# A change to a kernel

A Trainium2 kernel in raw Bass. Each change is traced through the code before it is run; then its result is given, and at the end why.

## The inputs

From the reference program:

~~~python
D_MODEL = 1024
BATCH = 1
SEQ = 256
DEPTH = 1
GRID_W = 64
CTX_LEN = 256
HEAD_DIM = 64
ROPE_THETA = 10000.0
NORM_EPS = 1e-6
F32 = jnp.float32
A_HEADS = 4
A_QK = HEAD_DIM
A_V = 2 * HEAD_DIM
A_QBLOCK = 128
B_HEADS = 4
B_DK = HEAD_DIM // 2
B_DV = HEAD_DIM
B_GATE_RANK = 16
B_GATE_TAU = 16.0
B_CHUNK = 64
C_HEADS = 4
C_DH = HEAD_DIM
NA_ROWS = 8
NA_COLS = 16
A_WIDTH = A_HEADS * A_V
B_WIDTH = B_HEADS * B_DV
C_WIDTH = C_HEADS * C_DH
MIX_WIDTH = A_WIDTH + B_WIDTH + C_WIDTH
IN_SIZES = (A_HEADS * 2 * A_QK, A_HEADS * 2 * A_QK, A_WIDTH,
            B_HEADS * B_DK, B_HEADS * B_DK, B_WIDTH, B_WIDTH, 2 * B_GATE_RANK,
            C_WIDTH, C_WIDTH, C_WIDTH)
IN_WIDTH = sum(IN_SIZES)
N_GROUPS = 4
EXPERTS_PER_GROUP = 8
N_EXPERTS = N_GROUPS * EXPERTS_PER_GROUP
TOP_K = 2
EXPERT_HIDDEN = 512
MOE_BLOCK = 128
DEPTH_2 = 2
CHUNK = 64
Q_BLOCK = 128
EPS = 1e-6
A_HEADS_2 = 8
A_NOPE = 64
A_ROPE = 32
A_VDIM = 64
A_QLORA = 256
A_KVLORA = 128
B_DIM = 64
POOL_CH = 64
def setup_inputs(seed=0):
    out = dict(first_inputs(seed))
    for name, value in second_inputs(seed + 1).items():
        if name != "x":
            out[name + "_2"] = value
    return out
def setup_inputs(seed=0):
    import zlib
    import numpy as np
    out = dict(_drawn_inputs(seed))
    spreads = {}
    factors = {'diff_sub_g': 3.909,
     'gla_b_decay': 3.305,
     'gla_norm_g': 5.83,
     'na_rel_bias': 50.343,
     'b_router_group': 7.248,
     'b_router_expert': 3.128,
     'q_norm_g_2': 3.09,
     'kv_norm_g_2': 3.105,
     'b_group_2': 8.0,
     'b_expert_2': 2.843,
     'final_g_2': 21.352,
     'pool_scale_2': 3.116}
    for name, (base, spread) in spreads.items():
        noise = np.random.default_rng([zlib.crc32(name.encode()), seed]).standard_normal(out[name].shape)
        drawn = base * np.exp(spread * noise) if base else spread * noise
        out[name] = jnp.asarray(drawn.astype(out[name].dtype))
    for name, factor in factors.items():
        out[name] = (out[name] * factor).astype(out[name].dtype)
    return out
~~~

## The kernel

This version passes the check below. Parts that the changes do not touch are left out, as marked.

~~~python
from contextlib import ExitStack
import numpy as np
import concourse.bass as bass
from concourse import mybir
F32 = mybir.dt.float32
I32 = mybir.dt.int32
ALU = mybir.AluOpType
ACT = mybir.ActivationFunctionType
AX = mybir.AxisListType.X
P = 128
D = 1024
KD = D // P
S = 256
NT = S // P
SLOT = 2048
HOME = 12
RING = 18
MORE = 3
ROUND = 6
UP = 4
TURN = RING // ROUND
NE = 32
NG = 4
EG = NE // NG
GRID = 64
GROUP = 4
W = 32
# ... lines 28 to 34 stand in the diff
def offsets(cols):
    at, out = 0, {}
    for name, n in cols.items():
        out[name] = (at, n)
        at += n
    return out, at
def rope_table(n_tokens, dim, positions):
    inv = np.float32(10000.0) ** (-np.arange(16, dtype=np.float32) / np.float32(16))
    cos, sin = [], []
    for pos in positions:
        ang = pos.astype(np.float32)[:, None] * inv.astype(np.float32)
        cos += [np.cos(ang), np.cos(ang)]
        sin += [-np.sin(ang), np.sin(ang)]
    cos, sin = (np.concatenate(x, axis=1).astype(np.float32) for x in (cos, sin))
    tile = lambda t: t.reshape(n_tokens // P, P, dim).transpose(1, 0, 2).reshape(P, -1)
    return tile(cos), tile(sin)
def shape_constants():
    r = np.arange(P)
    t = np.arange(S)
    c = {
        "ident": np.eye(P),
# ... lines 56 to 62 stand in the diff
        "step1": np.broadcast_to(2 * np.arange(8) + 1, (P, 8)),
        "step2": np.broadcast_to(np.arange(8) + 1, (P, 8)),
    }
    cos, sin = rope_table(S, 64, [t // GRID, t % GRID])
    q = r % GRID
    start = np.clip(q - 8, 0, GRID - 16)
    k = np.arange(GRID)
    inside = (k[None, :] >= start[:, None]) & (k[None, :] < start[:, None] + 16)
    s32, t32 = r[:, None] % 32, np.arange(32)[None, :]
    c1 = {
        "rope_cos": cos, "rope_sin": sin, "nb_mask": np.where(inside, 0.0, -BIG),
        "mask_fwd": t32 >= s32, "mask_bwd": s32 >= t32,
    }
    cos, sin = rope_table(S, 32, [t])
    pool = np.zeros((4, S, S))
    for g, w in enumerate((2, 4, 8, 16)):
        for tt in range(S):
            lo = max(0, tt - w + 1)
            pool[g, lo:tt + 1, tt] = np.float32(1.0) / np.float32(min(tt + 1, w))
            pool[g, tt, tt] -= 1.0
    pool = pool.reshape(4, 2, P, S).transpose(2, 0, 1, 3).reshape(P, -1)
    c2 = {
        "rope_cos": cos, "rope_sin": sin,
        "chunk_mask": np.where(r[None, :] // 64 <= r[:, None] // 64, 0.0, -BIG),
        "strict_mask": np.where(r[None, :] < r[:, None], 0.0, -BIG),
        "pool": pool,
    }
    pack = lambda d, cols: np.concatenate([np.asarray(d[n], np.float32).reshape(P, -1) for n in cols], axis=1)
    return {"const0": pack(c, CONST_COLS), "const1": pack(c1, CONST1_COLS), "const2": pack(c2, CONST2_COLS)}
# ... lines 92 to 118 left out
sumsq mean sqrt_done xn x_T xT_v xT_s unit_mm unit_v unit_s rot_tile zero_done
# ... lines 120 to 126 left out
const2 params2 written scale lam lam_sums lam_exp router_w zero_tile ranked w_cur """.split()
# ... lines 128 to 137 left out
        self.sems, self.n = sems, {name: 0 for name in sems}
# ... lines 139 to 147 left out
        self.sems = plan.sems
# ... lines 149 to 165 left out
        self.sems, self.n, self.pos = sems, {"piece_used": 0, "up_used": 0, "down_used": 0}, 0
# ... lines 167 to 200 left out
def hybrid_kernel(nc, ins, out):
    first_pieces, second_pieces = straight_pieces()
    row_places, n_rows = offsets(ROWS)
    c0, n_c0 = offsets(CONST_COLS)
    c1, n_c1 = offsets(CONST1_COLS)
    c2, n_c2 = offsets(CONST2_COLS)
    with ExitStack() as ctx:
        def sb(name, cols, dt=F32, rows=P):
            return ctx.enter_context(nc.sbuf_tensor(name, [rows, cols], dt))[:, :]
        sems = {name: ctx.enter_context(nc.semaphore(name)) for name in SEMS}
# ... lines 211 to 220 left out
        C0 = {n: const0[:, a:a + w] for n, (a, w) in c0.items()}
        ident, ones, tri = C0["ident"], C0["ones"], C0["tri"]
        small = sb("small", 400)
        modT = small[:, 0:96].rearrange("p (j i) -> p j i", i=2)
        scaleT = small[:, 96:120].rearrange("p (n k) -> p n k", k=KD)
# ... lines 226 to 231 left out
        gain_pk = cols[:, 64:80].rearrange("p (l k) -> p l k", k=KD)
        norm2_pk, scale_pk, shift_pk = cols[:, 40:48], cols[:, 48:56], cols[:, 56:64].unsqueeze(2)
        psum = ctx.enter_context(nc.psum_tensor("psum", [P, 8, 512], F32))
        ps = [psum[:, b, :] for b in range(8)]
# ... lines 236 to 240 left out
        hTf = area(KD * 2 * S)
# ... lines 242 to 258 left out
        more = [arena[:, 16896 + SLOT * n:16896 + SLOT * n + SLOT] for n in range(MORE)]
        hT = hTf.rearrange("p (k n) -> p k n", k=KD)
        h2T = cxf.rearrange("p (k n) -> p k n", k=KD)
# ... lines 262 to 270 left out
        mixT = mixf.rearrange("p (k n) -> p k n", k=KD)
# ... lines 272 to 296 left out
        silu_sb, hid, hidT = work[:, 800:928], work[:, 928:1056], work[:, 1056:1184]
        y_sb = work[:, 1440:1952]
        gate_y = work[:, 1696:1952]
        raw = work[:, 1952:2464]
        got = work[:, 2464:2976]
        junk, junk2, cq_tmp = work[:, 2048:3072], psum[:, 4:6, :].rearrange("p b n -> p (b n)"), mixf[:, 0:256]
        router_w = arena[:, 15360:15648].rearrange("p (k n) -> p k n", k=KD)
        rt = arena[:, 15648:16896]
        ranks = rt[:, 1104:1104 + 4 * (NE + GROUP)].rearrange("p (r e) -> p r e", e=NE + GROUP)
        chosen = rt[:, 128:192].rearrange("p (t e) -> p t e", t=NT)
        lg = rt[:, 192:272].rearrange("p (t n) -> p t n", t=NT)
        lg5 = lg.rearrange("p t (r e) -> p t r e", e=EG)
        first5 = rt[:, 0:80].rearrange("p (t r e) -> p t r e", t=NT, e=EG)
        top5, mark5 = (rt[:, a:a + 10].rearrange("p (t r) -> p t r", t=NT) for a in (80, 90))
        top4, mark4 = (rt[:, a:a + 8].rearrange("p (t r) -> p t r", t=NT) for a in (100, 108))
        second4, rest4 = (rt[:, a:a + 64].rearrange("p (t g e) -> p t g e", t=NT, e=EG) for a in (272, 336))
        r4 = rt[:, 480:480 + 8 * 6].rearrange("p (n t g) -> p n t g", t=NT, g=NG)
        r1 = rt[:, 544:544 + 2 * 16].rearrange("p (n t) -> p n t", t=NT)
        extra_f = rt[0:1, 664:696]
# ... lines 316 to 321 stand in the diff
        gates_dram = [bias_dram[GRID * 28 * P + D * i:GRID * 28 * P + D * i + D] for i in range(4)]
        res_tmp = arena[:, 18432:19456]
        def lie(start, n):
            return arena[:, start:start + n]
        const2 = lie(4096, n_c2)
        C2 = {n: const2[:, a:a + w] for n, (a, w) in c2.items()}
        low = 4096 + n_c2
        cq = lie(low, 832).rearrange("p (t n) -> p t n", t=NT)
        pool_u = lie(low + 832, 512).rearrange("p (t n) -> p t n", t=NT)
        bqT = lie(low + 1344, 512).rearrange("p (h n) -> p h n", h=2)
        bkT = lie(low + 1856, 512).rearrange("p (h n) -> p h n", h=2)
        bv = lie(low + 2368, 512).rearrange("p (t n) -> p t n", t=NT)
        pool_dT = lie(low + 2880, 512).rearrange("p (c n) -> p c n", c=2)
        pool_w = lie(low + 3392, 128).rearrange("p (c n) -> p c n", c=2)
        st_z = lie(low + 3520, 1536).rearrange("p (m n) -> p m n", m=2)
        rot2a = lie(low + 5056, 256).rearrange("p (h n) -> p h n", h=8)
        rot2b = lie(low + 5312, 256).rearrange("p (h n) -> p h n", h=8)
        key_rot = lie(low + 5568, 64).rearrange("p (t n) -> p t n", t=NT)
        st_e = lie(14336, 1536).rearrange("p (m n) -> p m n", m=2)
# ... lines 341 to 366 left out
        def w_cols(slot, width):
            return piece_at(slot, KD * width).rearrange("p (k n) -> p k n", k=KD)
# ... lines 369 to 457 left out
        def attention_pe(pe, at, kinds, between=None, fill=None):
            items = items_of(kinds)
            def scores(i):
# ... lines 461 to 463 left out
                for m in range(2):
                    if kind == "mla":
                        q, k = q2T[0:96, 2 * g + m, P * t:P * t + P], k2T[0:96, 2 * g + m, 0:P * (t + 1)]
                    else:
                        k_all = knT if kind == "na" else kaT
                        r = slice(64 * m, 64 * m + 64)
# ... lines 470 to 472 left out
            def turns(i):
# ... lines 474 to 478 left out
                for m in range(1 if kind == "diff" else 2):
                    bank = turned_of(kind, i, m)
                    for c in range(keys_of(kind, t) // P):
                        mm = pe.transpose(bank[:, P * c:P * c + P], pr_of(kind)[:, i % 2, m, P * c:P * c + P], ident)
# ... lines 483 to 521 left out
        def attention_act(act, at, kinds, between=None):
# ... lines 523 to 535 left out
            def copies(i):
# ... lines 537 to 542 left out
                for m in range(1 if kind == "diff" else 2):
                    bank = turned_of(kind, i, m)
                    ins_ = act.activation(prT_of(kind)[:, group % 2, m, 0:c, P * t:P * t + P],
                                          bank[:, 0:P * c].rearrange("p (c n) -> p c n", c=c), ACT.Copy)
# ... lines 547 to 558 left out
        def attention_dve(dve, at, link, kinds, between=None):
            items = items_of(kinds)
            scale = {"na": 1.0, "diff": 0.125, "mla": 96.0 ** -0.5}
            def maxima(i):
# ... lines 563 to 568 left out
                if kind == "mla":
                    z = score_of(kind, i)[:, :, n - P:n]
                    link(dve.tensor_tensor(z, z,
                                           C2["chunk_mask"].unsqueeze(1).broadcast_to([P, 2, P]), ALU.add))
# ... lines 573 to 626 left out
        def residual_dve(dve, at, link, bank, done, gate=None, quarters=False, first=None):
            if done == "out_mm":
                at(done, 3)
            for t in range(NT):
# ... lines 631 to 637 left out
                if done == "out_mm" and t == NT - 1:
                    for n in range(2):
                        if n:
                            dve.wait_ge(*at(done))
                        half, src = slice(512 * n, 512 * n + 512), ps[bank + 2 * t + n]
# ... lines 643 to 655 left out
        def root_ahead_act(act):
            act.activation(cols[:, 88:89], ones[:, 0:1], ACT.Sqrt)
# ... lines 658 to 706 left out
        def norm_dve(dve, at, link, scale, shift, by_partition=False):
            rstd_dve(dve, at, link)
            for t in range(NT):
                dst, src = xn[:, t, :], X[:, t, :]
                if by_partition:
                    dst = dst.rearrange("q (k p) -> q k p", k=KD)
                    src = src.rearrange("q (p k) -> q k p", k=KD)
                dve.tensor_scalar(dst, src, rstd[:, t:t + 1], None, ALU.mult).then_inc(sems["xn"], 1)
            turned_dve(dve, at, scale, shift)
        def turned_dve(dve, at, scale, shift):
            for b in range(2):
                dve.wait_ge(*at.plus("x_T", b + 1))
                for k in (2 * b, 2 * b + 1):
                    src = ps[4 + b][:, S * (k % 2):S * (k % 2) + S]
                    if shift is None:
                        ins_ = dve.tensor_scalar(h2T[:, k, :], src, scale[:, k:k + 1], None, ALU.mult)
                    else:
                        ins_ = dve.tensor_scalar(h2T[:, k, :], src, scale[:, k:k + 1], shift[:, k, 0:1], ALU.mult, ALU.add)
                ins_.then_inc(sems["xT_v"], 1)
            at("x_T", 4)
# ... lines 727 to 729 left out
        def turned_act(act, at, scale, shift):
            for b in range(2, 4):
                act.wait_ge(*at.plus("x_T", b + 1))
                for k in (2 * b, 2 * b + 1):
                    src = ps[4 + b][:, S * (k % 2):S * (k % 2) + S]
                    ins_ = act.activation(h2T[:, k, :], src, ACT.Identity, scale=scale[:, k:k + 1],
                                          bias=0.0 if shift is None else shift[:, k, 0:1])
                ins_.then_inc(sems["xT_s"], 1)
            at("x_T", 4)
        def clear_pe(pe, at, adds):
            pe.wait_ge(*at("zero_tile"))
            at("resid", adds - NT)
            for t in range(NT):
                pe.wait_ge(*at("resid"))
                for b in range(2 * t, 2 * t + 2):
                    pe.matmul(ps[b], zeros, X[:, t, 0:512], start=True, stop=True)
        def idle_pe(pe, n, bank=6):
            for _ in range(n):
                pe.matmul(ps[bank], ident, const0[:, 0:512], start=True, stop=True)
        def idle_sum_pe(pe, n):
            for _ in range(n):
                pe.matmul(ps[0], zeros, const0[:, 0:512], start=False, stop=True, skip_group_check=True)
        def norm_pe(pe, at, idle):
            for t in range(NT):
                pe.wait_ge(*at("xn"))
                for b in range(4):
                    for k in (2 * b, 2 * b + 1):
                        o = S * (k % 2) + P * t
                        mm = pe.transpose(ps[4 + b][:, o:o + P], xn[:, t, P * k:P * k + P], ident)
                    if t == NT - 1:
                        mm.then_inc(sems["x_T"], 1)
            idle(1)
            pe.wait_ge(*at("xT_v", 2))
            pe.wait_ge(*at("xT_s", 2))
        def final_dve(dve, at, link):
            rstd_dve(dve, at, link)
# ... lines 766 to 775 stand in the diff
            r = ps[5][:, 0:3 * NE].rearrange("p (n e) -> p n e", e=NE)
            pe.matmul(r[:, 0, :], tri, chosen[:, 0, :], start=True, stop=True)
            pe.matmul(r[:, 1, :], tri, chosen[:, 1, :], start=True, stop=False)
            pe.matmul(r[:, 1, :], ones, chosen[:, 0, :], start=False, stop=True)
            for t in range(NT):
                mm = pe.matmul(r[:, 2, :], ones, chosen[:, t, :], start=(t == 0), stop=(t == 1))
# ... lines 782 to 787 stand in the diff
            act.activation(r1[:, 6, :], r1[:, 6, :], ACT.Exp).then_inc(sems["lg_exp"], 1)
        def route_dve(dve, at, link, which):
            def first_of(x, rows_, top, mark, where):
                wide = [P, NT, rows_, EG]
                flat = where.rearrange("p t r e -> p (t r e)")
                link(dve.tensor_reduce(top, x, AX, ALU.max))
                link(dve.tensor_tensor(where, x, top.unsqueeze(3).broadcast_to(wide), ALU.is_equal))
                link(dve.scalar_tensor_tensor(flat, flat, -16.0, C0["iota8"][:, 0:NT * rows_ * EG], ALU.mult, ALU.add))
                link(dve.tensor_reduce(mark, where, AX, ALU.min))
# ... lines 797 to 804 stand in the diff
            first_of(lg5, 1 + NG, top5, mark5, first5)
            link(dve.scalar_tensor_tensor(rest4, first5[:, :, 1:, :], -BIG, lg5[:, :, 1:, :], ALU.mult, ALU.add))
            first_of(rest4, NG, top4, mark4, second4)
            link(dve.tensor_tensor(rest4, first5[:, :, 1:, :], second4, ALU.add))
            dve.tensor_tensor(chosen.rearrange("p t (g e) -> p t g e", g=NG), rest4, group_marks(), ALU.mult)\
                .then_inc(sems["route"], 1)
            dve.tensor_tensor(r4[:, 1, :, :], lg[:, :, 0:NG], top5[:, :, 0:1].broadcast_to([P, NT, NG]), ALU.subtract)\
                .then_inc(sems["lg"], 1)
            dve.tensor_tensor(r4[:, 2, :, :], top5[:, :, 1:], first5[:, :, 0, 0:NG], ALU.mult)
            link(dve.tensor_tensor(r4[:, 3, :, :], top4, first5[:, :, 0, 0:NG], ALU.mult))
            link(dve.tensor_reduce(r1[:, 3:6:2, :], r4[:, 2:4, :, :], AX, ALU.add))
            dve.tensor_tensor(r1[:, 6, :], r1[:, 5, :], r1[:, 3, :], ALU.subtract).then_inc(sems["lg"], 1)
            dve.wait_ge(*at("route"))
            dve.wait_ge(*at("rank_mm"))
            r = ps[5][:, 0:3 * NE].rearrange("p (n e) -> p n e", e=NE)
            link(dve.scalar_tensor_tensor(chosen, r[:, 0:NT, :], 1.0, chosen, ALU.add, ALU.mult))
            if which == 1:
                link(dve.tensor_scalar(ranks[:, 0:NT, 0:NE], chosen, -1.0, None, ALU.add))
            else:
                for t in range(NT):
                    ins_ = dve.tensor_scalar(woven(ranks[:, t, 0:NE]), chosen[:, t, :].rearrange("p (g b e) -> p g b e", g=NG, b=NG),
                                             -1.0, None, ALU.add)
                link(ins_)
        def woven(x):
            return x.rearrange("p (b g e) -> p g b e", b=NG, g=NG)
        def group_marks():
            return first5[:, :, 0, 0:NG].unsqueeze(3).broadcast_to([P, NT, NG, EG])
        def route_gates_dve(dve, at, link, which):
            wide = lambda x: x.unsqueeze(2).unsqueeze(3).broadcast_to([P, NT, NG, EG])
# ... lines 834 to 843 left out
            if which == 1:
                link(dve.tensor_tensor(ranks[:, NT:, 0:NE].rearrange("p t (g e) -> p t g e", g=NG), rest4, group_marks(),
                                       ALU.mult))
            else:
                for t in range(NT):
                    ins_ = dve.tensor_tensor(woven(ranks[:, NT + t, 0:NE]), rest4[:, t].rearrange("p g (b e) -> p g b e", e=2),
                                             first5[:, t, 0, 0:NG].unsqueeze(2).unsqueeze(3).broadcast_to([P, NG, NG, 2]), ALU.mult)
                link(ins_)
        def extra_rounds_dve(dve, at, link, which):
            r = ps[5][:, 0:3 * NE].rearrange("p (n e) -> p n e", e=NE)
            at_once = experts_of(which)
            link(dve.tensor_scalar(extra_f, r[0:1, 2, :], 1.0 / W, None, ALU.mult))
            link(dve.tensor_tensor(extra_cmp, extra_f.unsqueeze(2).broadcast_to([1, NE, 8]),
                                   C0["step2"][0:1, :].unsqueeze(1).broadcast_to([1, NE, 8]), ALU.is_gt))
            link(dve.tensor_reduce(extra_f, extra_cmp, AX, ALU.add))
            if which == 1:
                dve.tensor_copy(extra[:, NE:NE + 1], extra_f[:, 0:1])
                link(dve.tensor_copy(extra[:, 0:NE], extra_f))
            else:
                link(dve.tensor_reduce(extra_m.rearrange("p (b g) -> p g b", b=NG),
                                       extra_f.rearrange("p (g b e) -> p g b e", g=NG, b=NG), AX, ALU.max))
                link(dve.tensor_copy(extra[:, 0:NE // at_once], extra_m[:, 0:NE // at_once]))
# ... lines 866 to 868 left out
        def next_extra(eng, name, own):
            place = slice(own, own + 1) if isinstance(own, int) else bass.ds(own, 1)
# ... lines 871 to 874 left out
        def each_round(eng, name, at, which, per_turn, round_, last_round=None, done=None, apart=0, counted=False):
            n_rounds = NE // experts_of(which)
# ... lines 877 to 899 left out
        def quadrant(j):
            return slice(W * j, W * j + W)
        U, Y, G, GT = ps[4], ps[5], ps[6], ps[7]
        def experts_pe(pe, at, plan, which, part):
# ... lines 904 to 910 left out
            stage = plan.stage(NE // at_once)
# ... lines 912 to 928 left out
            def turn_gathered():
                for b in range(blocks):
                    mm = pe.transpose(GT[:, P * b:P * b + P], raw[:, P * b:P * b + P], ident)
# ... lines 932 to 935 left out
            def turn_gates():
                for t in range(NT):
                    mm = pe.transpose(U[:, S + P * t:S + P * t + P], sel_gate[:, t, :], ident)
                mm.then_inc(sems["w_ct"], 1)
            def combine(half_done=None):
                for t in range(NT):
                    for n in range(n_col):
                        r = slice(w * n, w * n + w)
# ... lines 944 to 949 left out
            def up(turn, i):
                out_ = lambda j: U[quadrant(j), 0:2 * P].rearrange("p (u n) -> p u n", u=2)
                if which == 1:
                    for piece in range(4):
                        wt = slot_ready(turn, i, piece).rearrange("p (k u q n) -> p k u q n", k=2, u=2, q=4)
                        for kk in range(2):
                            k = 2 * piece + kk
                            for j in range(4):
                                mm = pe.matmul(out_(j), chosen_rows(k, 0), wt[:, kk, :, j, :],
                                               start=(k == 0), stop=(k == KD - 1))
                else:
                    for piece in range(4):
                        slot_ready(turn, i, piece)
                    for k in range(KD):
                        for j in range(4):
                            e, half = j // 2, j % 2
                            wt = pair_of(i, e)[:, :, S * k + P * half:S * k + P * half + P]
                            mm = pe.matmul(out_(j), chosen_rows(k, e), wt, start=(k == 0), stop=(k == KD - 1))
# ... lines 968 to 985 left out
            def round_(turn, i, own, last):
# ... lines 987 to 1004 left out
                pe.transpose(U[:, 0:P], hid, ident).then_inc(sems["w_ht"], 1)
# ... lines 1006 to 1021 left out
        def experts_act(act, at, which, part):
# ... lines 1023 to 1025 left out
            def gathered(count):
                act.wait_ge(sems["w_g"], count)
                act.activation(raw[:, 0:wide], G[:, 0:wide], ACT.Copy).then_inc(sems["w_raw"], 1)
            def round_(turn, i, own, last):
# ... lines 1030 to 1035 left out
                act.activation(hidT, U[:, 0:P], ACT.Copy).then_inc(sems["w_hsb"], 1)
                if which == 2:
                    act.wait_ge(sems["w_y"], v)
                    act.activation(y_sb[:, 0:wide], Y[:, 0:wide], ACT.Copy).then_inc(sems["w_ysb"], 1)
# ... lines 1040 to 1046 left out
        def experts_dve(dve, at, link, which, part, scale, shift):
# ... lines 1048 to 1052 left out
            ids = C0["slot32"][:, 0:W]
            it = now[:, 0:4 * at_once].rearrange("p (r e) -> p r e", e=at_once)
            split = lambda x: x[:, 0:P * blocks].rearrange("p (b j s) -> p b j s", b=blocks, s=w)
            by_chunk = lambda x: x.rearrange("p (j b) -> p b j", b=blocks).unsqueeze(3).broadcast_to([P, blocks, n_col, w])
# ... lines 1057 to 1060 left out
            def marks():
                for t in range(NT):
                    ins_ = dve.tensor_tensor(sel[:, t, 0:w].rearrange("p (e s) -> p e s", e=at_once),
                                             ids.unsqueeze(1).broadcast_to([P, at_once, W]),
                                             it[:, t, :].unsqueeze(2).broadcast_to([P, at_once, W]), ALU.is_equal)
                ins_.then_inc(sems["w_sel"], 1)
            def gates(count):
                dve.wait_ge(sems["w_sel"], count)
                for t in range(NT):
                    full = [P, n_col, at_once, W]
                    ins_ = dve.tensor_tensor(sel_gate[:, t, :].rearrange("p (n e s) -> p n e s", n=n_col, e=at_once),
                                             sel[:, t, 0:w].rearrange("p (e s) -> p e s", e=at_once).unsqueeze(1)
                                             .broadcast_to(full),
                                             it[:, NT + t, :].unsqueeze(1).unsqueeze(3).broadcast_to(full), ALU.mult)
# ... lines 1075 to 1144 left out
                           ap=[base.ap[0], (2 * S, 4), (S + P, 2), (1, 32)])
        def second_block_loads(sp, plan, straight):
            for layer in range(2):
                straight(second_pieces, layer)
                pairs = [NG * g + b for b in range(NG) for g in range(NG)]
                expert_loads(sp, plan, second_sources(layer), (sems["q_sb"], NT * (1 + layer)), 2 + layer, NT * (3 + 2 * layer),
                             pairs)
        def second_block_pool(pool, at):
            for layer in range(2):
                pool.wait_ge(sems["moe_mm"], 1 + layer)
                if layer == 0:
                    pool.wait_ge(*at("fin_x", NT))
                pool.dma_start(const2, ins["const2"]).then_inc(sems["const2"], 16)
                for m in range(2):
                    pool.dma_start(pool_w[64 * m:64 * m + 64, :, :], ins["pool_w_2"][layer]
                                   .rearrange("(c m) k n -> m k c n", m=2)[m]).then_inc(sems["pool_w"], 16)
                pool.wait_ge(*at("mixed"))
                for name, dst in (("w_group_2", router_w[:, :, 0:NG]), ("w_expert_2", router_w[:, :, NG:])):
                    pool.dma_start(dst, ins[name][layer].rearrange("(p k) n -> p k n", p=P)).then_inc(sems["router_w"], 16)
# ... lines 1164 to 1170 stand in the diff
        def second_block_pe(pe, at, plan, piece_ready):
            for layer in range(2):
                idle_pe(pe, 2 - layer)
                for n in (2 - layer, 2):
                    pe.wait_ge(*at("resid"))
                    idle_pe(pe, n)
                for _ in range(NT if layer == 0 else 0):
                    pe.wait_ge(*at("xg"))
                    idle_pe(pe, 1)
                norm_pe(pe, at, lambda n: idle_pe(pe, n, bank=0))
                slot = piece_ready(("win2", 0))
                w = w_cols(slot, WIN2_WIDTH[0])
                for part in range(2):
                    for c in range(2):
                        for k in range(KD):
                            col = 256 * part + P * c
                            mm = pe.matmul(ps[4 + part][:, S * c:S * c + S], w[:, k, col:col + P], h2T[:, k, :],
                                           start=(k == 0), stop=(k == KD - 1))
                    mm.then_inc(sems["p2_mm"], 1)
# ... lines 1190 to 1193 left out
                def tokens_mm(part):
                    for t in range(NT):
                        for k in range(KD):
                            mm = pe.matmul(ps[6 + part][:, S * t:S * t + S], h2T[:, k, P * t:P * t + P],
                                           w[:, k, S * part:S * part + S], start=(k == 0), stop=(k == KD - 1))
# ... lines 1199 to 1202 left out
                for t in range(NT):
                    for m in range(2):
                        for hp in range(2):
                            n = P * (t + 1)
                            r = slice(64 * m, 64 * m + 64)
# ... lines 1208 to 1223 left out
                for t in range(NT):
                    for k in range(KD):
                        mm = pe.matmul(ps[4 + t][:, 0:416], h2T[:, k, P * t:P * t + P], w[:, k, 0:416],
                                       start=(k == 0), stop=(k == KD - 1))
# ... lines 1228 to 1231 left out
                for b, (t, c) in enumerate(((0, 0), (1, 0), (1, 1))):
                    for h in range(4):
                        mm = pe.transpose(ps[b][:, P * h:P * h + P], st_block(st_e, h, t)[:, P * c:P * c + P], ident)
# ... lines 1235 to 1238 left out
                for g in range(4):
                    r = slice(64 * (g % 2), 64 * (g % 2) + 64)
# ... lines 1241 to 1254 left out
                for t in range(NT):
                    for c in range(3):
                        mm = pe.transpose(ps[4 + t][:, P * c:P * c + P], cq[:, t, P * c:P * c + P], ident)
# ... lines 1258 to 1276 left out
                for t in range(NT):
                    pe.wait_ge(*at("q_sb"))
                    pe.wait_ge(*at("kv_sb"))
                    for b in range(4):
                        src = q_tok if b < 2 else k_tok
                        for h in range(4):
                            mm = pe.transpose(ps[4 * t + b][0:96, P * h:P * h + P], src[:, t, 4 * (b % 2) + h, :], ident)
# ... lines 1284 to 1297 left out
        def second_block_act(act, at, link):
            for layer in range(2):
                (turned_act if layer == 0 else norm_act)(act, at, PT["norm1_g_2"][:, KD * layer:KD * layer + KD], None)
                act.wait_ge(*at("p2_mm"))
                act.activation(bqT.rearrange("p h n -> p (h n)"), ps[4], ACT.Copy, scale=0.125).then_inc(sems["p2_s"], 1)
# ... lines 1303 to 1309 left out
                act.activation(pool_dT.rearrange("p c n -> p (c n)"), ps[6], ACT.Copy).then_inc(sems["pool_ds"], 1)
                at("p2_mm", 3)
                for t in range(NT):
                    act.wait_ge(*at("p2_mm"))
                    act.activation(cq[:, t, :], ps[4 + t][:, 0:416], ACT.Copy).then_inc(sems["p2_s"], 1)
# ... lines 1315 to 1319 left out
                for b, (t, c) in enumerate(((0, 0), (1, 0), (1, 1))):
                    ins_ = act.activation(st_pT[:, :, c, P * t:P * t + P], ps[b].rearrange("p (h n) -> p h n", h=4), ACT.Copy)
# ... lines 1322 to 1324 left out
                for t in range(NT):
                    act.wait_ge(*at("kv_mm"))
                    kv = psum[:, 4 * t + 2:4 * t + 4, :].rearrange("p b n -> p (b n)").rearrange("p (h u n) -> p h u n", h=8, u=2)
                    act.activation(k_tok[:, t, :, 0:64], kv[:, :, 0, :], ACT.Copy)
                    act.activation(v2[:, t, :, :], kv[:, :, 1, :], ACT.Copy).then_inc(sems["kv_sb"], 1)
                for t in range(NT):
                    for b in range(2):
                        act.wait_ge(*at.plus("head_T", 4 * t + b + 1))
                        act.activation(q2T[0:96, 4 * b:4 * b + 4, P * t:P * t + P],
                                       ps[4 * t + b][0:96, :].rearrange("p (h n) -> p h n", h=4), ACT.Copy)\
# ... lines 1335 to 1340 left out
        def second_block_dve(dve, at, link):
            for layer in range(2):
                if layer == 0:
                    turned_dve(dve, at, PT["norm1_g_2"][:, 0:KD], None)
                    gain_dve(dve)
                else:
                    norm_dve(dve, at, link, PT["norm1_g_2"][:, KD:2 * KD], None)
# ... lines 1348 to 1353 left out
                mask = C2["strict_mask"].unsqueeze(1).broadcast_to([P, 2, P])
# ... lines 1355 to 1365 left out
                for t in range(NT):
                    for h in range(4):
                        n = P * (t + 1)
                        ins_ = dve.tensor_tensor_scan(st_block(st_s, h, t)[:, ::-1], ones[:, 0:1].broadcast_to([P, n]),
# ... lines 1370 to 1406 left out
                for t in range(NT):
                    dve.wait_ge(*at("q_mm"))
                    q = psum[:, 4 * t:4 * t + 2, :].rearrange("p b n -> p (b n)")[:, 0:768].rearrange("p (h n) -> p h n", h=8)
                    cos = C2["rope_cos"][:, 32 * t:32 * t + 32].unsqueeze(1).broadcast_to([P, 8, 32])
                    sin = C2["rope_sin"][:, 32 * t:32 * t + 32]
                    dve.tensor_copy(q_tok[:, t, :, 0:64], q[:, :, 0:64])
                    for b in range(2):
                        dve.tensor_tensor(rot2b[:, :, 16 * b:16 * b + 16], q[:, :, 80 - 16 * b:96 - 16 * b],
                                          sin[:, 16 * b:16 * b + 16].unsqueeze(1).broadcast_to([P, 8, 16]), ALU.mult)
                    dve.tensor_copy(k_tok[:, t, :, 64:96], key_rot[:, t, :].unsqueeze(1).broadcast_to([P, 8, 32]))
# ... lines 1417 to 1430 left out
                dve.wait_ge(*at("router_w", 64))
# ... lines 1432 to 1457 left out
        def _(pool):
# ... lines 1459 to 1471 left out
            pool.dma_start(router_b[:, 0:NG], ins["b_router_group"].to_broadcast([P, NG])).then_inc(sems["params2"], 16)
            pool.dma_start(router_b[:, NG:NG + NE], ins["b_router_expert"].to_broadcast([P, NE])).then_inc(sems["params2"], 16)
# ... lines 1474 to 1485 left out
            for dram, part in zip(gates_dram, (2, 5, 4, 3)):
                pool.dma_start(dram.rearrange("(k p) -> p k", p=P), modT[:, KD * part:KD * part + KD, 0],
# ... lines 1488 to 1491 left out
                    off = (7 * h + 3 - r) * P + 63
                    pitch = 28 * P - 1
                    src = bias_dram[off:off + GRID * pitch].rearrange("(q n) -> q n", n=pitch)[:, 0:4 * P]\
                        .rearrange("q (k c) -> q k c", k=4)[:, :, 0:GRID]
                    pool.dma_start(nb_bias[64 * (r % 2):64 * (r % 2) + 64, r // 2, h, :]
                                   .rearrange("q (k c) -> q k c", k=4), src).then_inc(sems["loaded_bias"], 16)
            pool.wait_ge(sems["loaded_bias"], 64 + 16 * 16)
            for t in range(NT):
                b4 = nb_bias[:, t, :, :].rearrange("p h (k c) -> p (h k) c", c=GRID)
                pool.tensor_tensor(b4, b4, C1["nb_mask"].unsqueeze(1).broadcast_to([P, 16, GRID]), ALU.add)\
                    .then_inc(sems["bias_masked"], 1)
            pool.wait_ge(sems["gate_row"], 64)
            for dram, dst in zip(gates_dram[2:], (scale_pk, shift_pk[:, :, 0])):
                pool.dma_start(dst, dram.rearrange("(p k) -> p k", p=P)).then_inc(sems["rows_pk"], 16)
            pool.wait_ge(sems["pv_sb"], 2)
            pool.dma_start(gate_sb, gates_dram[0].rearrange("(o n) -> o n", o=1).to_broadcast([P, D]))\
                .then_inc(sems["gate_mix_in"], 16)
            pool.wait_ge(*at("mixed"))
            pool.dma_start(router_w[:, :, 0:NG], ins["w_router_group"][0].rearrange("(p k) n -> p k n", p=P))\
# ... lines 1511 to 1517 stand in the diff
                               .to_broadcast([W, S])).then_inc(sems["gate_moe_in"], 16)
            pool.wait_ge(sems["up_used"], UP)
            pool.dma_start(final_g, ins["final_g"].rearrange("(o n) -> o n", o=1).to_broadcast([P, D]))                .then_inc(sems["final_gain"], 16)
            second_block_pool(pool, at)
        @block.tensor
        def _(pe):
            at = Tally(sems)
            plan = Ring(sems)
            for name in ("pe", "pe_more"):
                windows[name] = counter(pe, f"window_{name}")
            def piece_ready(piece):
                slot, sem, value, _ = plan.place(dmas_of(piece))
                pe.wait_ge(sem, value)
                return slot
            def turn(dst, src):
                return pe.transpose(dst, src, ident[0:src.shape[0], 0:src.shape[0]])
            pe.wait_ge(sems["params"], PARAMS)
            turn(ps[4][:, 0:n_rows], rows[0:n_rows, :]).then_inc(sems["c_T"], 1)
# ... lines 1536 to 1559 left out
            def tokens_turn(chunks):
                for k in chunks:
                    if k >= 4:
                        pe.wait_ge(sems["xT_v" if k % 2 == 0 else "xT_s"], (k - 4) // 2 + 1)
# ... lines 1564 to 1566 left out
                    mm.then_inc(sems["x_T"], 1)
# ... lines 1568 to 1571 left out
            tokens_turn(range(4, KD))
            pe.wait_ge(*at("xT_v", 4))
            pe.wait_ge(*at("xT_s", 4))
# ... lines 1575 to 1578 left out
            for n, (kind, of, what, i, who) in enumerate(UNITS):
                if kind != "X" and of != piece:
                    if 2 <= of <= 5:
                        modulate(next(mods))
                    if of == 5:
# ... lines 1584 to 1586 left out
                        for d in range(2):
                            for g in range(4):
                                r = slice(32 * g, 32 * g + 32)
# ... lines 1590 to 1597 left out
                if what == "gb":
                    for k in range(KD):
                        for g in range(4):
                            mm = pe.matmul(bank[32 * g:32 * g + 32, 0:P], w[:, k, 0:32], hT[:, k, P * g:P * g + P],
                                           start=(k == 0), stop=(k == KD - 1))
                elif kind == "T":
                    col, m, tokens = where[what]
                    for k in range(KD):
                        mm = pe.matmul(bank[0:m, 0:tokens], w[:, k, col + P * i:col + P * i + m], hT[:, k, 0:tokens],
                                       start=(k == 0), stop=(k == KD - 1))
                elif kind == "K":
                    for k in range(KD):
                        mm = pe.matmul(bank, hT[:, k, P * i:P * i + P], w[:, k, :], start=(k == 0), stop=(k == KD - 1))
# ... lines 1611 to 1631 left out
            for d in range(2):
                pe.wait_ge(*at("gla_qk"))
                blocks_mm(square(slice(0, P), d, P - P * d, P), d, "l0", "l0", P * d, P - P * d, P)
                for u in range(2):
                    o = P * u
                    key, query = 64 * d, 64 - 64 * d
                    blocks_mm(square(slice(key, key + 64), u, o + query, 64), d, "l1", "l1", o + key, o + query, 64)
                    for v in range(2):
                        key, query = 64 * v + 32 * d, 64 * v + 32 - 32 * d
                        blocks_mm(square(slice(key, key + 32), u, o + query, 32), d, "l2", "l2", o + key, o + query, 32)
                    for j in range(4):
                        a = 32 * j
                        rows_ = slice(a, a + 32)
# ... lines 1645 to 1656 left out
            def between_na(i):
                if i == -1:
                    gla_values_pe(pe, at)
                if i == 0:
                    pe.wait_ge(*at("o_sq"))
                    for t in range(NT):
                        for b in range(2):
                            o = S + 4 * t + 2 * b
                            mm = pe.matmul(ps[6][:, o:o + 2], gl_s[:, b, P * t:P * t + P], C0["ones64"][:, 0:P:64],
                                           start=True, stop=True)
                    mm.then_inc(sems["gla_ss"], 1)
                if i == 3:
                    pe.wait_ge(*at("gla_sqrt"))
                    pe.wait_ge(*at.plus("pv_sb", 1))
                    for t in range(NT):
                        for h in range(4):
                            rows_ = slice(64 * (h % 2), 64 * (h % 2) + 64)
                            mm = pe.matmul(ps[6 + h // 2][rows_, S + P * t:S + P * t + P],
                                           gl_r[:, 4 * t + h:4 * t + h + 1].broadcast_to([P, 64]), ident,
# ... lines 1676 to 1680 left out
            for b in range(2):
                mm = pe.matmul(ps[6 + b], ones, oS[:, 2 * b:2 * b + 2, :].rearrange("p h n -> p (h n)"), start=True, stop=True)
# ... lines 1683 to 1694 left out
        def _(act):
# ... lines 1696 to 1709 left out
            act.dma_start(gain_pk, ins["norm2_g_2"].rearrange("l (p k) -> p l k", k=KD)).then_inc(sems["params"], 16)
            act.dma_start(norm2_pk, ins["norm2_g"].rearrange("l (p k) -> p (l k)", k=KD)).then_inc(sems["params"], 16)
# ... lines 1712 to 1725 left out
            def mod_copy(j):
# ... lines 1727 to 1729 left out
                act.activation(mod_row[:, j % 2, :], ps[j % 2][:, 0:P], ACT.Copy).then_inc(sems["mod_row"], 1)
# ... lines 1731 to 1733 left out
            for k in range(1, KD, 2):
                act.wait_ge(sems["x_T"], k + 1)
                link(act.activation(hT[:, k, 0:S], ps[4 + k % 4][:, 0:S], ACT.Identity,
                                    bias=modT[:, k, 0:1], scale=scaleT[:, 0, k:k + 1]))
                act.activation(hT[:, k, S:2 * S], ps[4 + k % 4][:, S:2 * S], ACT.Identity,
                               bias=modT[:, k, 1:2], scale=scaleT[:, 1, k:k + 1]).then_inc(sems["xT_s"], 1)
            at("x_T", KD)
# ... lines 1741 to 1759 left out
            for n, (kind, of, what, i, who) in enumerate(UNITS):
# ... lines 1761 to 1775 left out
                if kind == "X":
                    dst = qaT if what == "qa" else kaT
                    ins_ = act.activation(dst[:, :, P * i:P * i + P], bank.rearrange("p (c n) -> p c n", c=4), ACT.Copy)
                elif what == "qb":
                    ins_ = act.activation(qbT, bank[:, 0:S], ACT.Copy, scale=32.0 ** -0.5)
                elif what == "gb":
                    ins_ = act.activation(glow[:, 0:P], bank[:, 0:P], ACT.Copy)
                elif what == "rb":
                    ins_ = act.activation(rT[:, i, :], bank[:, 0:S], ACT.Silu)
                elif what == "qn":
                    ins_ = act.activation(qnT[:, i, :], bank[:, 0:S], ACT.Copy, scale=0.125)
                elif what == "kn":
                    ins_ = act.activation(knT[:, i, :], bank, ACT.Copy)
                else:
                    ins_ = act.activation(va[:, i, :], bank, ACT.Copy)
# ... lines 1791 to 1794 left out
            for h in range(4):
                act.activation(ctT[h].rearrange("p s n -> p (s n)"), ps[4 + h], ACT.Copy).then_inc(sems["c_sb"], 1)
# ... lines 1797 to 1813 left out
        def _(dve):
# ... lines 1815 to 1831 left out
            def mod_columns(j):
                dve.wait_ge(*at("mod_t"))
                dve.tensor_tensor(modT[:, 4 * j:4 * j + 4, :],
                                  ps[2 + j % 2][:, 0:P].rearrange("p (g i) -> p g i", i=32)[:, :, 0:2],
                                  PT["b_mod"][:, 4 * j:4 * j + 4].unsqueeze(2).broadcast_to([P, 4, 2]), ALU.add)\
# ... lines 1837 to 1840 left out
            for i in range(2):
                link(dve.tensor_scalar(scaleT[:, i, :], modT[:, KD:2 * KD, i], 1.0, None, ALU.add))
                link(dve.tensor_tensor(scaleT[:, i, :], scaleT[:, i, :], PT["norm1_g"], ALU.mult))
            dve.sem_inc(sems["scale"], 1)
            for k in range(0, KD, 2):
                dve.wait_ge(sems["x_T"], k + 1)
                link(dve.tensor_scalar(hT[:, k, 0:S], ps[4 + k % 4][:, 0:S], scaleT[:, 0, k:k + 1], modT[:, k, 0:1],
                                       ALU.mult, ALU.add))
                dve.tensor_scalar(hT[:, k, S:2 * S], ps[4 + k % 4][:, S:2 * S], scaleT[:, 1, k:k + 1],
                                  modT[:, k, 1:2], ALU.mult, ALU.add).then_inc(sems["xT_v"], 1)
            at("x_T", KD)
# ... lines 1852 to 1857 left out
            def rotate(bank, tile):
                cos = C1["rope_cos"][:, 64 * tile:64 * tile + 64].unsqueeze(1).broadcast_to([P, 8, 64])
# ... lines 1860 to 1862 left out
                for b in range(2):
                    dve.tensor_tensor(b4[:, :, :, b, :], x4[:, :, :, 1 - b, :],
                                      s4[:, :, b, :].unsqueeze(1).broadcast_to([P, 8, 2, 16]), ALU.mult)
                return cos
            def gates():
# ... lines 1868 to 1875 left out
                for d in range(2):
                    for s in range(2):
                        ins_ = dve.tensor_tensor_scan(pre[:, d, s, :], ones[:, 0:1].broadcast_to([P, S]),
# ... lines 1879 to 1883 left out
            def decayed(d):
# ... lines 1885 to 1887 left out
                for lv in range(4):
# ... lines 1889 to 1891 left out
                    link(dve.tensor_tensor(dif[:, lv, :].rearrange("p (b n) -> p b n", n=blk), v,
                                           v[:, :, mid:mid + 1].broadcast_to([P, S // blk, blk]), ALU.subtract))
# ... lines 1894 to 1974 left out
            link(dve.tensor_tensor(b4.rearrange("p h u n -> p (h u) n"), b4.rearrange("p h u n -> p (h u) n"),
                                   C1["mask_bwd"].unsqueeze(1).broadcast_to([P, 8, 32]), ALU.mult))
            dve.wait_ge(*at("at_sb"))
            for j in range(4):
                rows_ = slice(32 * j, 32 * j + 32)
                dg = diagonals(rows_, 32 * j)
                ins_ = dve.tensor_tensor(dg, dg, C1["mask_fwd"][rows_, :].unsqueeze(1).unsqueeze(1)
                                         .broadcast_to([32, 4, 2, 32]), ALU.mult)
            link(ins_)
            for j in range(4):
                rows_ = slice(32 * j, 32 * j + 32)
# ... lines 1986 to 2025 left out
            at("router_w", 32)
# ... lines 2027 to 2034 left out
def kernel(**inputs):
    import concourse.bacc as bacc
    from concourse.bass_utils import run_bass_kernel_spmd
    arrays = {n: np.ascontiguousarray(inputs[n]) for n in INS}
# ... lines 2039 to 2046 left out
~~~

## The check

Each version is built for the chip and then run in the instruction-level simulator with its race detector on. The run must end, and the outputs must be finite and agree with the reference within bounds. A version can fail by a data race, a semaphore race, a deadlock, NaN or inf, wrong values, a read of memory that it has not written, or a refusal by the build. The simulator fills memory that was never written with NaN and refuses most reads of bytes that still belong to an earlier tile.

## Change 1, to the kernel above

~~~diff
--- before.py
+++ after.py
@@ -28,7 +28,7 @@
 BIG = 1e30
 EPS = 1e-6
 LAM_INIT = 0.2
-CONST_COLS = {"ident": P, "ones": P, "tri": P, "ones64": P, "slot64": P, "slot32": P, "slot128": P, "iota8": 80,
+CONST_COLS = {"ident": P, "ones": P, "tri": P, "ones64": P, "stack": 64, "slot32": P, "slot128": P, "iota8": 80,
               "step1": 8, "step2": 8}
 CONST1_COLS = {"rope_cos": 2 * 64, "rope_sin": 2 * 64, "nb_mask": GRID, "mask_fwd": 32, "mask_bwd": 32}
 CONST2_COLS = {"rope_cos": 2 * 32, "rope_sin": 2 * 32, "chunk_mask": P, "strict_mask": P, "pool": 4 * 2 * S}
@@ -56,7 +56,7 @@
         "ones": np.ones((P, P)),
         "tri": r[:, None] < r[None, :],
         "ones64": (r[:, None] // 64) == (r[None, :] // 64),
-        "slot64": np.broadcast_to(r % 64, (P, P)),
+        "stack": (r[:, None] % 64) == np.arange(64)[None, :],
         "slot32": np.broadcast_to(r % 32, (P, P)),
         "iota8": np.broadcast_to(np.arange(80) % 8, (P, 80)),
         "slot128": np.broadcast_to(r, (P, P)),
@@ -316,6 +316,7 @@
         extra_cmp = rt[0:1, 704:960].rearrange("p (e j) -> p e j", j=8)
         extra = ctx.enter_context(nc.sbuf_tensor("extra", [1, NE + 1], I32))
         zeros = rt[:, 960:1088]
+        lgT = rt[:, 704:960]
         extra_m = rt[0:1, 1088:1104]
         final_g = arena[:, 19456:20480]
         gate_sb = vbf[:, D:2 * D]
@@ -766,10 +767,16 @@
             gain_dve(dve)
         def route_pe(pe, at, which):
             pe.wait_ge(*at("router_w", 32 if which == 1 else 64))
+            halves = [ps[4][0:NG + NE, 0:S], ps[6][64:64 + NG + NE, 0:S]]
+            for k in range(KD):
+                mm = pe.matmul(halves[k % 2], router_w[:, k, :], h2T[:, k, :], start=(k < 2), stop=(k >= KD - 2))
+                if k >= KD - 2:
+                    mm.then_inc(sems["x_T"], 1)
+            pe.wait_ge(*at("xT_s"))
+            pe.wait_ge(*at("xT_v"))
             for t in range(NT):
-                for k in range(KD):
-                    mm = pe.matmul(ps[4][:, 64 * t:64 * t + NG + NE], h2T[:, k, P * t:P * t + P], router_w[:, k, :],
-                                   start=(k == 0), stop=(k == KD - 1))
+                mm = pe.matmul(ps[7][:, 64 * t:64 * t + NG + NE], lgT[:, P * t:P * t + P], C0["stack"][:, 0:NG + NE],
+                               start=True, stop=True)
             mm.then_inc(sems["logits"], 1)
             idle_sum_pe(pe, 3)
             pe.wait_ge(*at("route"))
@@ -782,6 +789,9 @@
             mm.then_inc(sems["rank_mm"], 1)
             idle_sum_pe(pe, 1)
         def route_act(act, at):
+            act.wait_ge(*at("x_T"))
+            act.activation(lgT[0:NG + NE, :], ps[4][0:NG + NE, 0:S], ACT.Copy).then_inc(sems["xT_s"], 1)
+            at("x_T")
             act.wait_ge(*at("lg"))
             act.activation(r4[:, 1, :, :], r4[:, 1, :, :], ACT.Exp).then_inc(sems["lg_exp"], 1)
             act.wait_ge(*at("lg"))
@@ -797,8 +807,10 @@
                 link(dve.tensor_tensor(where, where, mark.unsqueeze(3).broadcast_to(wide), ALU.is_equal))
             dve.memset(ranks[:, :, NE:], -1.0)
             link(dve.memset(lg[:, :, NG:EG], -BIG))
+            dve.wait_ge(*at("x_T", 2))
+            dve.tensor_copy(lgT[64:64 + NG + NE, :], ps[6][64:64 + NG + NE, 0:S]).then_inc(sems["xT_v"], 1)
             dve.wait_ge(*at("logits"))
-            src = ps[4][:, 0:128].rearrange("p (t n) -> p t n", t=NT)
+            src = ps[7][:, 0:128].rearrange("p (t n) -> p t n", t=NT)
             bias = router_b.unsqueeze(1).broadcast_to([P, NT, NG + NE])
             dve.tensor_tensor(lg[:, :, 0:NG], src[:, :, 0:NG], bias[:, :, 0:NG], ALU.add)
             link(dve.tensor_tensor(lg[:, :, EG:EG + NE], src[:, :, NG:NG + NE], bias[:, :, NG:], ALU.add))
@@ -1164,7 +1176,7 @@
                 for name, dst in (("b_group_2", router_b[:, 0:NG]), ("b_expert_2", router_b[:, NG:])):
                     pool.dma_start(dst, ins[name][layer:layer + 1, :].to_broadcast([P, dst.shape[1]]))\
                         .then_inc(sems["router_w"], 16)
-                pool.memset(zeros, 0.0).then_inc(sems["zero_tile"], 1)
+                pool.memset(rt[:, 704:1088], 0.0).then_inc(sems["zero_tile"], 1)
             pool.wait_ge(sems["up_used"], UP * (NE + NE // 2 + 1))
             pool.dma_start(final_g, ins["final_g_2"].rearrange("(o n) -> o n", o=1).to_broadcast([P, D]))\
                 .then_inc(sems["final_gain"], 16)
@@ -1511,7 +1523,7 @@
                 .then_inc(sems["router_w"], 16)
             pool.dma_start(router_w[:, :, NG:], ins["w_router_expert"][0].rearrange("(p k) n -> p k n", p=P))\
                 .then_inc(sems["router_w"], 16)
-            pool.memset(zeros, 0.0).then_inc(sems["zero_tile"], 1)
+            pool.memset(rt[:, 704:1088], 0.0).then_inc(sems["zero_tile"], 1)
             pool.wait_ge(*at("logits"))
             for n in range(4):
                 pool.dma_start(gate_y[W * n:W * n + W, :], gates_dram[1][S * n:S * n + S].rearrange("(o n) -> o n", o=1)
~~~

### Trace

1. Hunks in order.
- `CONST_COLS`: "slot64" (128 columns) becomes "stack" (64).
- `shape_constants`: "stack" is `(r % 64) == arange(64)`, shape [128, 64].
- `lgT = rt[:, 704:960]`: new name on the arena, [128, 256]. Same columns as `extra_cmp` (partition 0 only).
- `route_pe`: logits become [36, 256] in two halves (`ps[4]` partitions 0-35, `ps[6]` partitions 64-99), two `x_T` increments, waits on `xT_s` and `xT_v`, then two matmuls with `stack` into `ps[7]`.
- `route_act`: wait `x_T`, copy `ps[4]` to `lgT[0:36]`, increment `xT_s`, skip one `x_T`.
- `route_dve`: wait `x_T` by 2, copy `ps[6]` to `lgT[64:100]`, increment `xT_v`; logits read from `ps[7]`.
- Two `pool.memset` calls widen from `zeros` (960:1088) to `rt[:, 704:1088]`.

2. Constants. Does anything depend on the old width? `offsets` rebuilds positions by name, and `n_c0` comes from it. `idle_pe` reads `const0[:, 0:512]`: ident, ones, tri and ones64 are 4 x 128 = 512, all before the change. `pack` casts the boolean array to float32 and reshapes to [128, 64], matching 64. No printed line uses "slot64"; the marks use "slot32". Left-out lines could name it, which cannot be decided here.

3. Operand shapes of the first matmuls. `lhsT = router_w[:, k, :]` is [128, 36], `rhs = h2T[:, k, :]` is [128, 256], out [36, 256] fp32: 1 KiB, within one bank. The second output starts at partition 64. The Trainium skill on the tensor engine asks for a column tile at 0/32/64/96; 36 columns from 64 reach 99, inside the array. Legal.

4. Accumulation. k=0 starts `ps[4]`, k=1 starts `ps[6]` (`start=(k < 2)`); k=2,4,6 add to `ps[4]`, k=3,5,7 to `ps[6]`; stops are k=6 and k=7. The groups are interleaved, but in different banks, so neither `start` clears the other's bits. Sum of even k in one half, odd k in the other: complete.

5. Are banks 4, 6 and 7 free? `norm_pe` transposes into banks 4-7. DVE reads 4 and 5 and raises `xT_v` twice; ACT reads 6 and 7 and raises `xT_s` twice. `norm_pe` ends with `at("xT_v", 2)` and `at("xT_s", 2)`, so before `route_pe` every reader has finished and `h2T` is complete.

6. `x_T` counts. With base B after the norm's four: k=6 gives B+1, k=7 gives B+2. ACT's tally is at B after `at("x_T", 4)`; `at("x_T")` waits B+1, when `ps[4]` is finished. The next `at("x_T")` skips to B+2. DVE's tally is also B; `at("x_T", 2)` waits B+2, when `ps[6]` is finished. All increments come from TensorE matmuls, which complete in program order per the skill, so no value can be met by a different increment. The following norm uses `at.plus("x_T", b + 1)`, relative to B+2 on both engines: in step.

7. `xT_s` and `xT_v`. Each rises once more per route, by ACT and DVE, and PE takes one more of each. The next `norm_pe` waits two further on each. The absolute waits (`(k - 4) // 2 + 1`) are in the first projection, before any route. Another consumer in left-out lines is not shown.

8. Deadlock? PE: eight matmuls, waits for ACT and DVE. ACT: waits B+1 only. DVE: two memsets, waits B+2 only, copies, then waits `logits`. PE then issues the two `ps[7]` matmuls and raises `logits`. No cycle. ACT's former first wait in `route_act` was "lg", later than `logits`, so arriving there does not need `logits` by any printed line.

9. Bank collisions. ACT reads bank 4 while k=7 writes bank 6: different banks. DVE reads bank 6 after PE's last write there. PE then writes bank 7, and DVE reads it only after `logits`, raised on the t=1 matmul. `idle_sum_pe` writes `ps[0]`. Later G (`ps[6]`) and GT (`ps[7]`) follow expert marks made by DVE after routing. Closed.

10. `lgT` contents. The stack matmul contracts all 128 partitions: rows 0-35 from ACT, 64-99 from DVE. Who writes 36-63 and 100-127? A zero weight times NaN would still be NaN. `pool.memset(rt[:, 704:1088], 0.0)` covers all 128 partitions and columns 704:960, in the first block and in both iterations of the second. Those rows are zero on each of three trips.

11. Is that memset ordered before the copies? ACT and DVE do not wait on `zero_tile`. `clear_pe` has `pe.wait_ge(*at("zero_tile"))`. `idle_sum_pe(pe, 3)` inside `route_pe` itself reads `zeros`, so in the passing kernel PE must have taken that wait, and the call cannot sit between the logits and that line; it precedes `route_pe`. Its call site is left out. Then memset -> `zero_tile` -> PE -> `x_T` -> ACT and DVE: an order through semaphores.

12. The widened memset's new bytes, arena columns 16352-16607. Printed occupants: `st_e` ends at 15872, `router_w` at 15648, `more` begins at 16896, and rt's own fields end at 664+32 below and start at 960 above. Only `extra_cmp` shares them. Its earlier DVE use belongs to the preceding expert stage, and the Pool waits for the next "mixed" first. Buffers on left-out lines could lie here; those would have to be read or written by something not ordered before "mixed" to clash, and the `zeros` and `router_w` writes at the same point lie on either side. Not decidable further.

13. `extra_cmp` against `lgT` in one layer. `extra_rounds_dve` writes partition 0 after routing; DVE had waited `logits`, so PE has read `lgT`, and PE had waited on ACT's write. Closed.

14. Result algebra. out[token, n] = sum over p of lgT[p, token] * stack[p, n] = lgT[n] + lgT[64+n], for n < 36. Rows 36-63 meet only columns 36-63, which `stack[:, 0:36]` omits. `ps[7][:, 64t:64t+36]` matches `src` as (t, n=64). The second `start=True` in bank 7 clears bits, not data; t=0's values stay. Bias and slices are unchanged.

15. Engine legality of the copies. ACT starts at partition 0 on both sides, DVE at 64 on both sides, 36 partitions, fp32. DVE has a single PSUM input, written to SBUF. Fine. Summation order changes only by rounding; a top-two flip would need a near tie.

16. Weighing. No fault follows from the printed lines. The riskiest access is the 128-row read of `lgT`, closed by the widened memset ordered through `zero_tile`. Residual risk: unseen uses of "slot64", of arena 16352-16607, or of `xT_v`. Forecast: the version should pass.

Verdict before the run: it passes the check (chance of passing: 83 in 100).

### Result

The version passed the check. It also gave the right result on a Trainium2 chip.

## Why change 1 passed

A near version failed with a data race:

~~~text
PsumBankConflict: PSUM bank conflict (core 0): PE WRITE(psum) and the earlier PE WRITE(psum) both use PSUM bank 7, partitions 0-31, and nothing orders them: the earlier instruction is PE instruction #1018 and engine PE is only synchronized with PE instructions through #1017. PSUM collision: two Tensor Engine matmuls from different row tiles (stationary operands at SBUF partitions 0 and 64, tiling mode 64x128) write the same PSUM bank quadrant (partitions 0-127 and 0-127) without ordering. The PE array runs different row tiles of one tiling mode concurrently; on trn2 this is NRT error 1004 (PSUM_COLLISION) at 4 or more fp32 columns per matmul and silently wrong sums at 1-2 columns.
[cut]
~~~

From that version to this one:

~~~diff
--- before.py
+++ after.py
@@ -29,5 +29,5 @@
 EPS = 1e-6
 LAM_INIT = 0.2
-CONST_COLS = {"ident": P, "ones": P, "tri": P, "ones64": P, "slot64": P, "slot32": P, "slot128": P, "iota8": 80,
+CONST_COLS = {"ident": P, "ones": P, "tri": P, "ones64": P, "stack": 64, "slot32": P, "slot128": P, "iota8": 80,
               "step1": 8, "step2": 8}
 CONST1_COLS = {"rope_cos": 2 * 64, "rope_sin": 2 * 64, "nb_mask": GRID, "mask_fwd": 32, "mask_bwd": 32}
@@ -57,5 +57,5 @@
         "tri": r[:, None] < r[None, :],
         "ones64": (r[:, None] // 64) == (r[None, :] // 64),
-        "slot64": np.broadcast_to(r % 64, (P, P)),
+        "stack": (r[:, None] % 64) == np.arange(64)[None, :],
         "slot32": np.broadcast_to(r % 32, (P, P)),
         "iota8": np.broadcast_to(np.arange(80) % 8, (P, 80)),
@@ -776,8 +776,6 @@
             pe.wait_ge(*at("xT_v"))
             for t in range(NT):
-                for m in range(2):
-                    r = slice(64 * m, 64 * m + NG + NE)
-                    mm = pe.matmul(ps[7][:, 64 * t:64 * t + NG + NE], lgT[r, P * t:P * t + P], ident[r, r],
-                                   start=(m == 0), stop=(m == 1))
+                mm = pe.matmul(ps[7][:, 64 * t:64 * t + NG + NE], lgT[:, P * t:P * t + P], C0["stack"][:, 0:NG + NE],
+                               start=True, stop=True)
             mm.then_inc(sems["logits"], 1)
             idle_sum_pe(pe, 3)
@@ -1179,5 +1177,5 @@
                     pool.dma_start(dst, ins[name][layer:layer + 1, :].to_broadcast([P, dst.shape[1]]))\
                         .then_inc(sems["router_w"], 16)
-                pool.memset(zeros, 0.0).then_inc(sems["zero_tile"], 1)
+                pool.memset(rt[:, 704:1088], 0.0).then_inc(sems["zero_tile"], 1)
             pool.wait_ge(sems["up_used"], UP * (NE + NE // 2 + 1))
             pool.dma_start(final_g, ins["final_g_2"].rearrange("(o n) -> o n", o=1).to_broadcast([P, D]))\
@@ -1526,5 +1524,5 @@
             pool.dma_start(router_w[:, :, NG:], ins["w_router_expert"][0].rearrange("(p k) n -> p k n", p=P))\
                 .then_inc(sems["router_w"], 16)
-            pool.memset(zeros, 0.0).then_inc(sems["zero_tile"], 1)
+            pool.memset(rt[:, 704:1088], 0.0).then_inc(sems["zero_tile"], 1)
             pool.wait_ge(*at("logits"))
             for n in range(4):
~~~

The weakest place is the pair of `stack` matmuls into `ps[7]`, which adds the two half sums now held on partitions 0-35 and 64-99 of `lgT`. Here `lgT[:, P * t:P * t + P]` spans all 128 partitions, so each token tile is one full-row matmul with `start=True, stop=True`. The contraction itself adds row n to row 64+n, and no second row tile writes the bank.

The near version did that sum with two matmuls per token tile, `lgT[r, ...]` against `ident[r, r]`, with `r` starting at 0 and then 64. Its message names exactly that: stationary operands at SBUF partitions 0 and 64, tiling mode 64x128, both writing bank 7 unordered. The deciding rule is in the message and in the Trainium skill's PSUM page: different row tiles of one tiling mode may not write one PSUM bank quadrant at the same time, and software must order them. Queue order does not.

Contracting 128 rows brings in rows 36-63 and 100-127, which no copy writes. The widened `pool.memset(rt[:, 704:1088], 0.0)` makes them zero, so the zero weights of `stack` meet finite data. No run of a version with `stack` but the old memset is shown.

The trace in hindsight. Steps 10 and 14 carried the forecast: the widened memset fills rows 36-63 and 100-127, and `stack` adds row n and row 64+n in one contraction. The trace never asked about row tiles: step 9 checks bank 7 against DVE's read, and step 14 notes the 128-row sum without saying that it keeps two row tiles off one bank. That is the risk the near version met. Step 11 inferred the call site of `clear_pe`, which is left out, and steps 2, 7 and 12 left open unseen uses of "slot64", `xT_v` and the arena columns. The pass under the race detector shows no such clash in the run; the unseen lines themselves stay unread.

To carry over. When a change sums partial results held at different start partitions, check whether separate matmuls from different row tiles write one PSUM bank unordered; if one full-row contraction replaces them, check that every contracted row has been written.
